# A change to a kernel

A Trainium2 kernel in Tile. Each change is traced through the code before it is run; then its result is given, and at the end why.

## The inputs

From the reference program:

~~~python
D_MODEL = 1024
BATCH = 1
SEQ = 512
DEPTH = 2
GRID_W = 64
CTX_LEN = 256
N_MIXERS = 2
N_ATTN_LAYERS = (DEPTH + 1) // 2
N_SSM_LAYERS = DEPTH // 2
EPS = 1e-6
HEAD_DIM = 64
N_HEADS = D_MODEL // HEAD_DIM
N_KV_HEADS = N_HEADS // 4
Q_PER_KV = N_HEADS // N_KV_HEADS
Q_DIM = N_HEADS * HEAD_DIM
QKV_DIM = (N_HEADS + 2 * N_KV_HEADS) * HEAD_DIM
WINDOW = 128
BLOCK = 128
ROPE_FREQS = HEAD_DIM // 4
ROPE_BASE = 10000.0
D_INNER = 2 * D_MODEL
SSM_HEAD_DIM = 64
SSM_HEADS = D_INNER // SSM_HEAD_DIM
SSM_GROUPS = 8
HEADS_PER_GROUP = SSM_HEADS // SSM_GROUPS
D_STATE = 128
D_CONV = 3
CHUNK = 128
CONV_DIM = D_INNER + 2 * SSM_GROUPS * D_STATE
IN_PROJ_DIM = D_INNER + CONV_DIM + 2 * SSM_HEADS
D_FF = ((8 * D_MODEL // 3 + 255) // 256) * 256
kernel_name = "hybrid_swa_ssd_diffusion_trunk"
F32 = jnp.float32
_drawn_inputs = setup_inputs
def setup_inputs(seed: int = 0) -> dict:
    key = jax.random.key(seed)
    ks = jax.random.split(key, 24)
    nrm = lambda k, shape, s: jax.random.normal(k, shape, F32) * s
    dt_init = jnp.exp(jax.random.uniform(ks[16], (N_SSM_LAYERS, 2, SSM_HEADS), F32,
                                         minval=math.log(1e-3), maxval=math.log(1e-1)))
    return {
        "x": nrm(ks[0], (BATCH, SEQ, D_MODEL), 1.0),
        "c": nrm(ks[1], (BATCH, D_MODEL), 1.0),
        "ctx": nrm(ks[2], (BATCH, CTX_LEN, D_MODEL), 1.0),
        "c_ctx": nrm(ks[3], (D_MODEL,), 1.0),
        "ada_w": nrm(ks[4], (DEPTH, D_MODEL, 6 * D_MODEL), 0.5 * D_MODEL ** -0.5),
        "ada_b": nrm(ks[5], (DEPTH, 6 * D_MODEL), 0.01),
        "norm_mix_g": 1.0 + nrm(ks[6], (DEPTH, D_MODEL), 0.05),
        "norm_ffn_g": 1.0 + nrm(ks[7], (DEPTH, D_MODEL), 0.05),
        "attn_w_qkv": nrm(ks[8], (N_ATTN_LAYERS, D_MODEL, QKV_DIM), D_MODEL ** -0.5),
        "attn_w_o": nrm(ks[9], (N_ATTN_LAYERS, Q_DIM, D_MODEL), Q_DIM ** -0.5),
        "attn_sinks": nrm(ks[10], (N_ATTN_LAYERS, N_HEADS), 1.0),
        "ssm_w_in": nrm(ks[11], (N_SSM_LAYERS, D_MODEL, IN_PROJ_DIM), D_MODEL ** -0.5),
        "ssm_conv_w": nrm(ks[12], (N_SSM_LAYERS, D_CONV, CONV_DIM), D_CONV ** -0.5),
        "ssm_conv_b": nrm(ks[13], (N_SSM_LAYERS, CONV_DIM), 0.01),
        "ssm_dt_bias": dt_init + jnp.log(-jnp.expm1(-dt_init)),
        "ssm_A_log": jnp.log(jax.random.uniform(ks[14], (N_SSM_LAYERS, 2, SSM_HEADS), F32, minval=1.0, maxval=16.0)),
        "ssm_D": 1.0 + nrm(ks[15], (N_SSM_LAYERS, SSM_HEADS), 0.1),
        "ssm_norm_g": 1.0 + nrm(ks[17], (N_SSM_LAYERS, D_INNER), 0.05),
        "ssm_w_out": nrm(ks[18], (N_SSM_LAYERS, D_INNER, D_MODEL), D_INNER ** -0.5),
        "ffn_w_gate": nrm(ks[19], (DEPTH, D_MODEL, D_FF), D_MODEL ** -0.5),
        "ffn_w_up": nrm(ks[20], (DEPTH, D_MODEL, D_FF), D_MODEL ** -0.5),
        "ffn_w_down": nrm(ks[21], (DEPTH, D_FF, D_MODEL), D_FF ** -0.5),
        "final_norm_g": 1.0 + nrm(ks[22], (D_MODEL,), 0.05),
    }
def setup_inputs(seed=0):
    import zlib
    import numpy as np
    out = dict(_drawn_inputs(seed))
    spreads = {}
    factors = {'ada_b': 3.406,
     'norm_mix_g': 2.797,
     'attn_sinks': 64.0,
     'ssm_conv_b': 8.0,
     'ssm_D': 44.944,
     'ssm_norm_g': 3.928}
    for name, (base, spread) in spreads.items():
        noise = np.random.default_rng([zlib.crc32(name.encode()), seed]).standard_normal(out[name].shape)
        drawn = base * np.exp(spread * noise) if base else spread * noise
        out[name] = __import__('jax').numpy.asarray(drawn.astype(out[name].dtype))
    for name, factor in factors.items():
        out[name] = (out[name] * factor).astype(out[name].dtype)
    return out
~~~

## The kernel

This version passes the check below. Parts that the changes do not touch are left out, as marked.

~~~python
from contextlib import ExitStack
import numpy as np
import concourse.bass as bass
import concourse.tile as tile
from concourse import mybir
from concourse._compat import with_exitstack
F32 = mybir.dt.float32
F32R = mybir.dt.float32r
AF = mybir.ActivationFunctionType
ALU = mybir.AluOpType
AX = mybir.AxisListType
PSUM = bass.MemoryType.PSUM
P = 128
D = 1024
KT = D // P
L = 512
NL = L // P
C = 256
NC_ = C // P
NT = NL + NC_
# ... lines 21 to 25 left out
G = 8
def shape_consts():
# ... lines 28 to 37 left out
    row, col = np.floor(pos / 64).astype(np.float32), (pos % 64).astype(np.float32)
    inv = (np.float32(10000.0) ** (-np.arange(16, dtype=np.float32) / np.float32(16))).astype(np.float32)
    ang = np.stack([row, col], axis=-1)[:, :, None].astype(np.float32) * inv
# ... lines 41 to 45 left out
class Weights:
# ... lines 47 to 60 left out
    def split(self, ap, gain=None, eng=None):
        nc = self.nc
        t = self.load(ap)
        n = ap.shape[1] * ap.shape[2]
        self.at += self.at % 2
        hi, lo = self.slot(), self.slot()
        if gain is None:
            nc.scalar.copy(out=hi[:, :n], in_=t[:, :n])
            (eng or nc.vector).tensor_tensor(out=lo[:, :n], in0=t[:, :n], in1=hi[:, :n].bitcast(F32), op=ALU.subtract)
        else:
            m = n // ap.shape[1]
            for i in range(ap.shape[1]):
                sl = slice(i * m, (i + 1) * m)
                g = gain[:, i:i + 1]
                nc.scalar.activation(out=hi[:, sl], in_=t[:, sl], func=AF.Copy, scale=g)
                nc.vector.scalar_tensor_tensor(out=lo[:, sl], in0=t[:, sl], scalar=g, in1=hi[:, sl].bitcast(F32),
                                               op0=ALU.mult, op1=ALU.subtract)
        return hi, lo
    def strassen(self, pairs, order, eng):
# ... lines 80 to 84 left out
        def put(i, j, src):
            hi, lo = f[i, j]
            nc.scalar.copy(out=hi, in_=src)
            nc.vector.tensor_tensor(out=lo, in0=src, in1=hi.bitcast(F32), op=ALU.subtract)
# ... lines 89 to 105 left out
def kernel_body(ctx: ExitStack, tc: tile.TileContext, x, c, ctx_in, c_ctx, ada_w, ada_b,
# ... lines 107 to 110 left out
    xs = [x[0, t * P:(t + 1) * P, :] for t in range(NL)] + [ctx_in[0, t * P:(t + 1) * P, :] for t in range(NC_)]
# ... lines 112 to 123 left out
        nc.tensor.matmul(ps, lhsT=ah, rhs=bh, start=start, stop=False)
        nc.tensor.matmul(ps, lhsT=ah, rhs=bl, start=False, stop=False)
        nc.tensor.matmul(ps, lhsT=al, rhs=bh, start=False, stop=stop)
# ... lines 127 to 140 left out
    pt = es_k.enter_context(tc.tile_pool(name="ptK", bufs=1, space=PSUM, reuse_waits="tile"))
    pk = es_k.enter_context(tc.tile_pool(name="pkA", bufs=6, space=PSUM, reuse_waits="tile"))
    with tc.tile_pool(name="init", bufs=1) as ip:
# ... lines 144 to 161 left out
        tp = pk.tile([P, 512], F32, tag="kv", name="tpA")
        nc.tensor.transpose(tp[:, 0:48], rowsA, ident[0:48, 0:48])
        nc.vector.tensor_copy(out=vecA, in_=tp[:, 0:48])
# ... lines 165 to 175 left out
    gates = {(i, j): dram.tile([2, D], F32, name=f"gate_{i}_{j}") for i in range(2) for j in (2, 5)}
    mod = {(i, j): cp.tile([P, 2, 8], F32, name=f"mod_{i}_{j}") for i in range(2) for j in range(6)}
    mod_gain = {(i, 1): gmix[i] for i in range(2)} | {(i, 4): gffn[i] for i in range(2)}
    def ada_steps(layer, ja, jb, ch, pp, slots=None):
        nm = f"{layer}_{ja}_{ch}"
        slots = slots or [(raw, "raw")]
        ps = pp.tile([P, 512], F32, tag="ada", name=f"ada_{nm}")
# ... lines 183 to 200 left out
        tp = ps
        for q in range(4):
            nc.tensor.transpose(tp[:, q * P:(q + 1) * P], sb[:, q * P:(q + 1) * P], ident)
        part = small.tile([P, 4, 2], F32, tag="adap", name=f"adap_{nm}")
        nc.vector.tensor_reduce(out=part, in_=tp.rearrange("p (q g s) -> p q s g", q=4, g=4)[:, :, 0:2, :], axis=AX.X, op=ALU.add)
# ... lines 206 to 222 left out
        for _ in ada_steps(*a):
            pass
    def rms(xt, junk, n, name):
        ss = small.tile([P, 1], F32, tag="ss", name=f"ss_{name}")
        nc.scalar.activation(out=junk, in_=xt, func=AF.Square, accum_out=ss)
# ... lines 228 to 236 left out
    def norm_steps(xt, v, layer, j, dst, name):
        xn = pools["nrm"].tile([P, D], F32, tag="xn", name=f"xn_{name}")
        r = rms(xt, xn, D, name)
        nc.vector.tensor_scalar(out=xn, in0=xt, scalar1=r, scalar2=None, op0=ALU.mult)
        yield
        for hf in range(2):
            ps = psum["c"].tile([P, 512], F32, name=f"ntr_{name}_{hf}")
# ... lines 244 to 262 left out
    def turn_oldest(keep=0):
        if len(lag) > keep:
            for _ in lag.pop(0):
                pass
    def on_pe():
        es = ExitStack()
        es.enter_context(tc.manual_schedule(engines={mybir.EngineType.PE}))
        return es
# ... lines 271 to 280 left out
        def tile(self, shape, dt, tag=None, name=None, bufs=None):
            return self.pool.tile(shape, dt, tag=self.tag, name=name, **self.kw)
    tr_ps = PP(pt, "t")
    def col_unit(w, kk, c0):
        return W.split(w[kk * 256:(kk + 1) * 256, c0:c0 + 512].rearrange("(k p) n -> p k n", p=P))
# ... lines 286 to 295 left out
    def load_x(t):
        xn[t] = early.tile([P, D], F32, name=f"xn0_{t}", bufs=1)
        nc.sync.dma_start(out=xn[t], in_=xs[t])
        sq = early.tile([P, D], F32, tag="sq", name=f"sq0_{t}", bufs=1)
        r = rms(xn[t], sq, D, f"l0_{t}")
        nc.vector.tensor_scalar(out=xn[t], in0=xn[t], scalar1=r, scalar2=None, op0=ALU.mult)
        hh[t] = hp.tile([P, KT, P], F32R, tag="hi", name=f"h0hi_{t}")
        hl[t] = hp.tile([P, KT, P], F32R, tag="lo", name=f"h0lo_{t}")
# ... lines 304 to 366 left out
    es_e.close()
# ... lines 368 to 373 left out
        ps = kvp[t]
# ... lines 375 to 381 left out
    def k_turn(t, pools):
        k0 = (t - NL) * P if t >= NL else C + t * P
        for i, dst in enumerate((kth, ktl)):
            tp = pools[i].tile([P, 512], F32R, tag="t", name=f"ktp_{t}_{i}")
            for g in range(4):
                nc.tensor.transpose(tp[:, g * P:(g + 1) * P], kk_of[t][:, i, g], identr)
            nc.scalar.copy(out=dst[:, :, k0:k0 + P], in_=tp.rearrange("p (g k) -> p g k", g=4).bitcast(F32))
# ... lines 389 to 396 left out
    def q_evac(w):
        t, b = work[w]
        ps = qps.pop(w)
# ... lines 400 to 404 left out
    def q_turn(w, i):
# ... lines 406 to 408 left out
        tp = pt.tile([P, 512], F32R, tag="t", name=f"qtp_{t}_{b}_{i}")
        for r in range(4):
            nc.tensor.transpose(tp[:, r * P:(r + 1) * P], qhl[w][:, 4 * i + r], identr)
        nc.scalar.copy(out=qT[t, b][:, 4 * i:4 * i + 4, :], in_=tp.rearrange("p (g k) -> p g k", g=4).bitcast(F32))
    qw = [col_units(w_qkv[0], 0), col_units(w_qkv[0], 512)]
    work = [(t, b) for t in (4, 5, 0, 1, 2, 3) for b in range(2)]
    es_m = on_pe()
# ... lines 416 to 430 left out
    es_k.close()
    pt = es_a.enter_context(tc.tile_pool(name="ptA", bufs=3, space=PSUM, reuse_waits="tile"))
    tr_ps = PP(pt, "t")
    pg = es_a.enter_context(tc.tile_pool(name="pgA", bufs=3, space=PSUM, reuse_waits="tile"))
    psS = es_a.enter_context(tc.tile_pool(name="psS", bufs=1, space=PSUM, reuse_waits="tile"))
# ... lines 436 to 439 left out
    def scores(t, b, h0, nh):
        q = qT[t, b]
        g = 2 * b + h0 // 4
        nm = f"{t}_{b}_{h0}"
        k_lo, k_hi = max(0, t - 1), min(NL - 1, t + 1)
        n = len(keys_of(t)) * P
        hd = slice(8 * b + h0, 8 * b + h0 + nh)
# ... lines 447 to 449 left out
        if t >= NL:
            S = psS.tile([P, 1024], F32, tag="S", name=f"S_{nm}")
            for r in range(nh):
                for i, kk in enumerate((kth, ktl)):
                    nc.tensor.matmul(S[:, r * C:(r + 1) * C], lhsT=q[:, h0 + r, :], rhs=kk[:, g, 0:C], start=i == 0, stop=i == 1)
            sv = S.rearrange("p (r n) -> p r n", r=nh)
            nc.vector.tensor_reduce(out=mx, in_=sv, axis=AX.X, op=ALU.max)
            nc.scalar.copy(out=pr[:, :, :n], in_=sv)
            yield
        for r in range(nh if t < NL else 0):
            S = psS.tile([P, 1024], F32, tag="S", name=f"S_{nm}_{r}")
            pv = pr[:, r, :n]
            for i, kk in enumerate((kth, ktl)):
                nc.tensor.matmul(S[:, 256:512], lhsT=q[:, h0 + r, :], rhs=kk[:, g, 0:C], start=i == 0, stop=i == 1)
                nc.tensor.matmul(S[:, 512:512 + n - C], lhsT=q[:, h0 + r, :],
                                 rhs=kk[:, g, C + k_lo * P:C + (k_hi + 1) * P], start=i == 0, stop=i == 1)
            sv = S[:, 256:256 + n]
# ... lines 467 to 476 left out
        soft[t, b, h0] = (pr, neg)
        yield
    def weights(t, b, h0, nh):
        pr, neg = soft[t, b, h0]
        nm = f"{t}_{b}_{h0}"
# ... lines 482 to 494 left out
    def values(t, b, h0, nh):
        pr, _ = soft.pop((t, b, h0))
        keys = keys_of(t)
        g = 2 * b + h0 // 4
        nm = f"{t}_{b}_{h0}"
        w = nh * P
        turned = []
        def turn(k0):
            kts = keys[k0:k0 + 4 // nh]
            m = w * len(kts)
            tp = pt.tile([P, 512], F32, tag="t", name=f"ptp_{nm}_{k0}")
            for a in range(len(kts)):
                for r in range(nh):
                    nc.tensor.transpose(tp[:, a * w + r * P:a * w + (r + 1) * P], pr[:, r, (k0 + a) * P:(k0 + a + 1) * P], ident)
            ph = late.tile([P, 512], F32, tag="ph", name=f"ph_{nm}_{k0}", bufs=3)
            evac(ph[:, :m], tp[:, :m])
            turned.append(ph)
        def use(k0):
            if b == 0 and h0 == 0 and k0 == 0:
                oh[t] = hp.tile([P, KT, P], F32R, tag="hi", name=f"ohi_{t}")
                ol[t] = hp.tile([P, KT, P], F32R, tag="lo", name=f"olo_{t}")
            if h0 % 4 == 0 and k0 == 0:
                po[t, g] = pg.tile([P, 512], F32, tag="g", name=f"po_{t}_{g}")
            dst = po[t, g][:, 64 * (h0 % 4):64 * (h0 % 4) + 64 * nh].rearrange("p (a q) -> p a q", q=P)
            ph = turned[k0 * nh // 4]
            for a, kt in enumerate(keys[k0:k0 + 4 // nh]):
                pv = ph[:, w * a:w * a + w].rearrange("p (a e q) -> p e a q", e=2, q=P)
                for e in range(2):
                    nc.tensor.matmul(dst[64 * e:64 * e + 64], lhsT=vt[kt][:, g, :], rhs=pv[:, e], start=k0 + a == 0,
                                     stop=k0 + a == len(keys) - 1)
            if k0 + 4 // nh >= len(keys) and (h0 + nh) % 4 == 0:
                pov = po.pop((t, g))[:, 0:2 * P].rearrange("p (a q) -> p a q", a=2)
# ... lines 527 to 530 left out
        return [lambda k0=k0: turn(k0) for k0 in ks], [lambda k0=k0: use(k0) for k0 in ks]
    seq, first_of = [], []
    for w, (t, b) in enumerate(work):
        nh = 2 if t < NL else 4
        first_of.append(len(seq))
        seq += [(t, b, h0, nh) for h0 in range(0, 8, nh)]
# ... lines 537 to 541 left out
    turns = []
    for w in range(2, len(work)):
        g_ = [(99, -9, lambda k=k, w=w: q_gemm(w, k, pg), w) for k in range(KT)]
        g_[-1] = (99, -9, lambda w=w: (q_gemm(w, KT - 1, pg), q_evac(w)), w)
        fill += g_[:2] + turns + g_[2:]
        turns = [(first_of[w] - (3 if w < 4 else 3), first_of[w - 1] - 2, lambda w=w, i=i: q_turn(w, i), -w) for i in range(2)]
        if w in (6, 7, 9, 10):
            fill += ada_pieces(*adas.pop(0))
    fill += ada_pieces(*adas.pop(0)) + turns
    while adas:
        fill += [(len(seq) - 2,) + f_[1:] for f_ in ada_pieces(*adas.pop(0))]
    owed = [0.0]
    def filler(i, share):
        need = max([(p_ + 1) / (f_[0] - i) if f_[0] > i else 99 for p_, f_ in enumerate(fill)] or [0])
        owed[0] += need * share
        while owed[0] >= 0.5:
            k_ = next((k for k, f_ in enumerate(fill) if f_[1] <= i), None)
            if k_ is None or any(f_[3] and f_[3] < 0 and (fill[k_][3] or 0) + f_[3] >= 2 for f_ in fill[:k_]):
                break
            f_ = fill.pop(k_)
            f_[2]()
            owed[0] -= 1
            if f_[3] is None:
                break
        owed[0] = min(owed[0], 1)
    def fill_now(n):
        for _ in range(n):
            fill.pop(0)[2]()
    for _ in scores(*seq[0]):
# ... lines 571 to 576 left out
    for _ in scores(*seq[1]):
# ... lines 578 to 584 left out
    for i, u in enumerate(seq):
# ... lines 586 to 594 left out
        for f_ in rest:
            f_()
# ... lines 597 to 601 left out
        for f_ in turn[2:]:
            f_()
        filler(i, 1 / 3)
        for f_ in use[1:-1]:
            f_()
        rest = use[-1:]
    for f_ in rest:
        f_()
    for f_ in fill:
        f_[2]()
    es_a.close()
    gp = ctx.enter_context(tc.tile_pool(name="gate", bufs=1, side="right", reuse_waits="tile"))
    es_q = ExitStack()
    hq = es_q.enter_context(tc.tile_pool(name="hQ", bufs=1, side="right", reuse_waits="tile"))
    es_n = ExitStack()
    pools["nrm"] = es_n.enter_context(tc.tile_pool(name="nrm0", bufs=2, side="right", reuse_waits="tile"))
    es_b = ExitStack()
    tb = es_b.enter_context(tc.tile_pool(name="tB", bufs=2, reuse_waits="tile"))
    pm = ctx.enter_context(tc.tile_pool(name="pm", bufs=2, space=PSUM, reuse_waits="tile"))
    psum = {k: PP(pm, k) for k in "abcd"}
    x_mid = dram.tile([NT, P, D], F32, name="x_mid")
# ... lines 623 to 633 left out
    def load_gate(layer, j, n):
        r = []
        for v in range(n):
            t = gp.tile([P, D], F32, tag=f"g{v}", name=f"gate_{layer}_{j}_{v}")
# ... lines 638 to 640 left out
    def add_gated(xt, ps, gate, hf, tmp, name):
# ... lines 642 to 644 left out
        nc.gpsimd.tensor_tensor(out=xt[:, sl], in0=xt[:, sl], in1=g, op=ALU.add)
    class Blocks:
# ... lines 647 to 649 left out
        def col(self, t):
# ... lines 651 to 655 left out
        def put(self, j, ks, src):
            hi, lo = [x_[:, ks] for x_ in self.f[j]]
            nc.scalar.copy(out=hi, in_=src)
            nc.vector.tensor_tensor(out=lo, in0=src, in1=hi.bitcast(F32), op=ALU.subtract)
# ... lines 660 to 679 left out
    h2 = Blocks([[0, 1, 4], [2, 3, 5]], [[hq.tile([P, 4, 384], F32R, name=f"h2_{i}{e}") for e in "hl"] for i in range(4)])
    G1 = load_gate(0, 2, 2)
    wo = [[W.split(w_o[0][kk * 256:(kk + 1) * 256, hf * 512:(hf + 1) * 512].rearrange("(k p) n -> p k n", p=P),
                   eng=nc.gpsimd if kk % 2 else nc.vector) for kk in range(4)] for hf in range(2)]
    x1 = {}
    for t, hf in [(t, hf) for t in (4, 0, 1, 5) for hf in range(2)] + [(t, hf) for hf in range(2) for t in (2, 3)]:
        v = 0 if t < NL else 1
        if hf == 0:
            x1[t] = tb.tile([P, D], F32, tag="x1", name=f"x1_{t}")
            nc.scalar.dma_start(out=x1[t], in_=xs[t])
        ps = psum["ab"[hf]].tile([P, 512], F32, name=f"wo_{t}_{hf}")
# ... lines 691 to 694 left out
        add_gated(x1[t], ps, G1[v], hf, tb, f"o_{t}_{hf}")
        if hf == 1 and t != 3 or hf == 0 and t == 2:
            turn_oldest()
        if hf == 1:
            nc.scalar.dma_start(out=x_mid[t], in_=x1[t])
            norm_later(x1[t], v, 0, 3, h2.dst(t), f"l0f_{t}")
    es_b.close()
    es_o.close()
    es_w.close()
# ... lines 704 to 708 left out
    def ffn(layer, h, extra, acc, xt, gate, es, sections, order, between, up_done, finish, mid):
        nt = len(xt)
# ... lines 711 to 718 left out
        def parts(a, m):
            r = pair(F32R, m)
            for (ah, al), (_, u_) in zip(r, a):
# ... lines 722 to 724 left out
        def up_first():
            a = pair(F32, "f0")
            us = [[[x_.rearrange("p (k n) -> p k n", k=KT) for x_ in W.split(src(w, m))] for w in (ffn_gate, ffn_up)] for m in range(2)]
            for e in range(8):
                y_, x_, i = e // 4, e // 2 % 2, e % 2
                ps = psum["ad"[e % 2]].tile([P, 512], F32, name=f"p_{layer}_{y_}_{x_}_{i}")[:, 0:nh]
# ... lines 731 to 746 left out
        def up_strassen(m):
# ... lines 748 to 750 left out
            for e, (i, j) in enumerate(seq):
                (c11, c12), (c21, c22) = [[a[x_][i][:, s_] for s_ in q] for x_ in range(2)]
                ps = psum["ac"[e % 2]].tile([P, 512], F32, name=f"p_{layer}_{m}_{i}_{j}")[:, 0:nh]
# ... lines 754 to 768 left out
        for si, size in enumerate(sections):
# ... lines 770 to 777 left out
            wd = [W.split(ffn_down[layer][m * P:(m + 1) * P, :].unsqueeze(1)) for m in ms]
# ... lines 779 to 782 left out
            def down(t, hf, i0, i1):
                if i0 == 0:
                    pd[t, hf] = psum["bd"[hf]].tile([P, 512], F32, name=f"pd_{layer}_{si}_{t}_{hf}")
                c0 = h.col(t)
# ... lines 787 to 792 left out
            for t, hf in groups:
# ... lines 794 to 798 left out
                elif si == 0:
# ... lines 800 to 804 left out
    xp = es_x.enter_context(tc.tile_pool(name="xres", bufs=1, reuse_waits="tile"))
    xt = []
    for t in range(NT):
        xt.append(xp.tile([P, D], F32, name=f"y_{t}"))
# ... lines 809 to 811 left out
    def ada_between(m):
        if m == 4:
            G2.extend(load_gate(0, 5, 2))
        if m == 18:
            for e, t in enumerate((4, 5, 0, 1, 2, 3)):
                r = raw.tile([P, D], F32, tag="raw", name=f"xr_{t}")
                nc.sync.dma_start(out=r, in_=x_mid[t])
                nc.gpsimd.tensor_tensor(out=xt[t], in0=xt[t], in1=G2[0 if t < NL else 1], op=ALU.mult)
                nc.vector.tensor_tensor(out=xt[t], in0=xt[t], in1=r, op=ALU.add)
        if m in [1,3,5,7,9,11,13,15,17,19] and chunks:
            ada_chunk(*chunks.pop(0), psum["d"], slots)
    es_t = ExitStack()
    def after_attention(e):
        if e < 2:
            turn_oldest()
        if e == 7:
            es_m[0].close()
    def more():
        es_n.close()
        ht = es_t.enter_context(tc.tile_pool(name="hT", bufs=1, side="right", reuse_waits="tile"))
        tmp = [xt[t][:, 0:768] for t in (5, 4, 3, 2, 1)]
        return ([[ht.tile([P, 4, 384], F32R, name=f"h2_{i}{e}") for e in "hl"] for i in range(4, 7)],
                [t_.rearrange("p (k n) -> p k n", k=2) for t_ in tmp])
    def up_done():
        es_t.close()
        es_q.close()
        pools["hr"] = ctx.enter_context(tc.tile_pool(name="hR", bufs=1, side="right", reuse_waits="tile"))
        pools["gt"] = ctx.enter_context(tc.tile_pool(name="gt", bufs=2, side="right", reuse_waits="tile"))
        pools["hc"] = es_h.enter_context(tc.tile_pool(name="hC", bufs=1, side="right", reuse_waits="tile"))
        pools["nrm"] = es_n1.enter_context(tc.tile_pool(name="nrm", bufs=2, side="right", reuse_waits="tile"))
        es_m[0] = on_pe()
    es_h, es_n1 = ExitStack(), ExitStack()
    hD = []
    def first_norm(t, hf, ps, tf):
        add_gated(xt[t], ps, G2[0 if t < NL else 1], hf, pools["gt"], f"d_0_{t}_{hf}")
# ... lines 847 to 850 left out
        turn_oldest(keep=1)
        for k_ in LA[t]:
            if k_ == "n":
                steps.append(ada_steps(*chunks.pop(0), psum["d"], slots))
            next(steps[-1], None)
        if t < NL:
            nc.scalar.dma_start(out=x_mid[t], in_=xt[t])
        norm_later(xt[t], 0 if t < NL else 1, 1, 0, h_slice(hD, t), f"l1_{t}")
    es_m = [es_m]
    steps = []
    LA = dict(zip((4, 5, 0, 1, 2, 3), "ns,s,ns,s,,".split(",")))
    es_f = ExitStack()
    ffn(0, h2, more, xt, xt, G2, es_f, [2]*9+[4], [4, 5, 0, 1, 2, 3], ada_between, up_done, first_norm, after_attention)
    es_f.close()
    es_x.close()
    es_w.close()
    es_ada.close()
# ... lines 868 to 885 left out
    sp = es_s.enter_context(tc.tile_pool(name="sp", bufs=2, reuse_waits="tile"))
    def dt_step():
        wh, wl = W.split(w_in[0][:, 6144:6208].rearrange("(k p) n -> p k n", p=P))
# ... lines 889 to 894 left out
        for n, hs, off in ((L, hD[0:2], 0), (C, hD[2:4], L)):
            ps = psum["a"].tile([P, 512], F32, name=f"dt_{n}")
# ... lines 897 to 899 left out
        tp = psum["d"].tile([P, 512], F32, name="dtT")
        for t in range(NT):
            nc.tensor.transpose(tp[:, t * 64:(t + 1) * 64], raw_dt[:, t * P:(t + 1) * P], ident[0:64, 0:64])
        nc.vector.tensor_copy(out=xv, in_=tp[:, :m])
# ... lines 904 to 918 left out
        pc = psum["b"].tile([P, 512], F32, name="cum_ps")
# ... lines 920 to 925 left out
        ptot = psum["b"].tile([P, 512], F32, name="tot_ps")
# ... lines 927 to 929 left out
        pe = psum["b"].tile([P, 512], F32, name="end_ps")
        pev = pe[:, 0:384].rearrange("p (t c) -> p t c", t=NT)
        for d in range(2):
            cs_ = slice(32 * d, 32 * d + 32)
            nc.tensor.matmul(pev[:, 0:NL, cs_], lhsT=tri[2 + d], rhs=da[:, 0:NL, cs_], start=True, stop=True)
            for u in range(2):
                t = NL + u
                far = u == d
                nc.tensor.matmul(pev[:, t, cs_], lhsT=tri[2 + d], rhs=da[:, t, cs_], start=True, stop=not far)
                if far:
                    nc.tensor.matmul(pev[:, t, cs_], lhsT=tri[4], rhs=da[:, NL + 1 - u, cs_], start=False, stop=True)
        nc.scalar.activation(out=dtw, in_=pev, func=AF.Exp)
        nc.vector.tensor_tensor(out=dtw, in0=dtw, in1=dt, op=ALU.mult)
        ct = psum["d"].tile([P, 512], F32, name="cumT")
        for t in range(NL):
            nc.tensor.transpose(ct[0:64, t * P:(t + 1) * P], cum[:, t, :], ident)
        rows = ta[0:64, 0:L]
        nc.scalar.copy(out=rows, in_=ct[0:64, :])
        nc.sync.dma_start(out=cum_rows.rearrange("d h n -> (d h) n"), in_=rows)
    def fm_unit(c0):
        wh, wl = W.split(w_in[0][:, c0:c0 + P].rearrange("(k p) n -> p k n", p=P))
        return wh.rearrange("p (k n) -> p k n", k=KT), wl.rearrange("p (k n) -> p k n", k=KT)
    def fm_gemm(unit, ctx_part, name):
        n = C if ctx_part else L
        hs = hD[2:4] if ctx_part else hD[0:2]
        ps = psum["a"].tile([P, 512], F32, name=name)
        for k in range(KT):
            mm3(ps[:, :n], unit[0][:, k, :], unit[1][:, k, :], hs[0][:, k, :], hs[1][:, k, :], k == 0, k == KT - 1)
        return ps
    def conv(ps, n, f, dst):
        u = sp.tile([P, 512], F32, tag="u", name=f"u_{f}_{n}")
        nc.scalar.copy(out=u[:, :n], in_=ps[:, :n])
        ps = u
        nc.scalar.activation(out=dst, in_=ps[:, :n], func=AF.Identity, bias=conv_bias[:, f:f + 1], scale=conv_taps[1][:, f:f + 1])
        nc.vector.scalar_tensor_tensor(out=dst[:, 1:n], in0=ps[:, 0:n - 1], scalar=conv_taps[0][:, f:f + 1], in1=dst[:, 1:n],
                                       op0=ALU.mult, op1=ALU.add)
        nc.vector.scalar_tensor_tensor(out=dst[:, 0:n - 1], in0=ps[:, 1:n], scalar=conv_taps[2][:, f:f + 1], in1=dst[:, 0:n - 1],
                                       op0=ALU.mult, op1=ALU.add)
        nc.scalar.activation(out=dst, in_=dst, func=AF.Silu)
    def project(g):
        r = {}
        r["xt"] = sp.tile([P, NL, 256], F32, tag="xt", name=f"xt_{g}")
        r["xc"] = sp.tile([P, NC_, 256], F32, tag="xc", name=f"xc_{g}")
        r["bt"] = sp.tile([P, NL, P], F32, tag="bt", name=f"bt_{g}")
        r["bc"] = sp.tile([P, NC_, P], F32, tag="bc", name=f"bc_{g}")
        r["B"] = sp.tile([P, L], F32, tag="B", name=f"B_{g}")
        r["C"] = sp.tile([P, L], F32, tag="C", name=f"C_{g}")
        r["z"] = sp.tile([P, NL, 256], F32, tag="z", name=f"z_{g}")
        units = {}
        def unit_of(c0):
            if c0 not in units:
# ... lines 981 to 987 stand in the diff
        def x_gemm(i):
            m = 2 * g + i
            xf = sp.tile([P, L], F32, tag="xf", name=f"xf_{g}_{i}")
            conv(fm_gemm(unit_of(DIN + m * P), False, f"px_{g}_{i}"), L, m, xf)
            return lambda: to_rows(xf, NL, r["xt"][:, :, i * P:(i + 1) * P], f"xT_{g}_{i}", nc.vector.tensor_copy)
        def xc_gemm(i):
            m = 2 * g + i
            xcf = sp.tile([P, C], F32, tag="xcf", name=f"xcf_{g}_{i}")
            conv(fm_gemm(unit_of(DIN + m * P), True, f"pxc_{g}_{i}"), C, m, xcf)
            return lambda: to_rows(xcf, NC_, r["xc"][:, :, i * P:(i + 1) * P], f"xcT_{g}_{i}", nc.scalar.copy)
        def b_gemm():
            conv(fm_gemm(unit_of(2 * DIN + g * P), False, f"pb_{g}"), L, 16 + g, r["B"])
            return lambda: to_rows(r["B"], NL, r["bt"], f"bT_{g}", nc.scalar.copy)
        def bc_gemm():
# ... lines 1002 to 1015 stand in the diff
            if not zu:
                for i in range(2):
                    zu.append(W.split(w_in[0][i * 512:(i + 1) * 512, g * 256:(g + 1) * 256].rearrange("(k p) n -> p k n", p=P)))
            ps = psum["a"].tile([P, 512], F32, name=f"pz_{g}_{t}")
            hh_, hl_ = h_slice(hD, t)
            for k in range(KT):
                wh, wl = zu[k // 4]
# ... lines 1023 to 1030 stand in the diff
        mh, ml = [], []
        def bc64(ap):
            return ap.unsqueeze(2).broadcast_to([P, 4, 64])
        cb = [sp.tile([P, NL, P], F32, tag=f"cb{d}", name=f"cb_{g}_{d}", bufs=1) for d in range(2)]
        H = sp.tile([P, NL, 2, 256], F32, tag="H", name=f"H_{g}", bufs=1)
        def cb_step():
            ps = psum["b"].tile([P, 512], F32, name=f"cb_ps_{g}")
            for t in range(NL):
                nc.tensor.matmul(ps[:, t * P:(t + 1) * P], lhsT=r["B"][:, t * P:(t + 1) * P], rhs=r["C"][:, t * P:(t + 1) * P],
                                 start=True, stop=True)
            for d in range(2):
                nc.vector.tensor_tensor(out=cb[d], in0=ps.rearrange("p (t i) -> p t i", t=NL),
                                        in1=tri[d].unsqueeze(1).broadcast_to([P, NL, P]), op=ALU.mult)
        def weighted(src, t, dirs, name):
            xw = sp.tile([P, 2, 256], F32, tag="xw", name=name)
            for d in dirs:
# ... lines 1047 to 1057 stand in the diff
            to = t + 1 if d == 0 else t - 1
            dst = H[:, to, d, :]
# ... lines 1060 to 1084 stand in the diff
            e = R[:, 0]
            nc.vector.tensor_tensor(out=e, in0=e, in1=cum[:, :, col:col + 1].broadcast_to([P, NL, P]), op=ALU.subtract)
            for t in range(NL):
                nc.vector.scalar_tensor_tensor(out=e[:, t, :], in0=R[:, 1, t, :], scalar=cum[:, t, 32 + col:33 + col], in1=e[:, t, :],
                                               op0=ALU.subtract, op1=ALU.min)
            nc.scalar.activation(out=e, in_=e, func=AF.Exp)
            w = sp.tile([P, NL, P], F32, tag="w", name=f"w_{g}_{h}")
            nc.gpsimd.tensor_tensor(out=w, in0=cb[0], in1=dt[:, 0:NL, col:col + 1].broadcast_to([P, NL, P]), op=ALU.mult)
            for t in range(NL):
# ... lines 1094 to 1099 stand in the diff
                nc.tensor.matmul(py[:, t, :], lhsT=w[:, t, :], rhs=r["xt"][:, t, hs], start=True, stop=True)
            nc.vector.scalar_tensor_tensor(out=y[:, :, h, :], in0=r["xt"][:, :, hs], scalar=dskip[:, col:col + 1], in1=py,
                                           op0=ALU.mult, op1=ALU.add)
        def out_step(t):
            po = psum["b"].tile([P, 512], F32, name=f"po_{g}_{t}")
            nc.tensor.matmul(po, lhsT=r["C"][:, t * P:(t + 1) * P], rhs=H[:, t].rearrange("p d f -> p (d f)"), start=True, stop=True)
            yo = sp.tile([P, 2, 4, 64], F32, tag="yo", name=f"yo_{g}_{t}")
            pov = po.rearrange("p (d h f) -> p d h f", d=2, h=4)
            ev = ecum[:, t, :].rearrange("p (d c) -> p d c", d=2)[:, :, 4 * g:4 * g + 4].unsqueeze(3).broadcast_to([P, 2, 4, 64])
            nc.vector.tensor_tensor(out=yo, in0=pov, in1=ev, op=ALU.mult)
            yt = y[:, t]
            nc.gpsimd.tensor_tensor(out=yo[:, 0], in0=yo[:, 0], in1=yo[:, 1], op=ALU.add)
            nc.gpsimd.tensor_tensor(out=yt, in0=yt, in1=yo[:, 0], op=ALU.add)
            yf = sp.tile([P, 256], F32, tag="yf", name=f"yf_{g}_{t}")
            nc.vector.tensor_tensor(out=yf, in0=yt.rearrange("p h f -> p (h f)"), in1=r["z"][:, t, :], op=ALU.mult)
# ... lines 1115 to 1124 stand in the diff
        for q in range(2):
            yr = pool.tile([P, 512], F32, name=f"yr_{half}_{t}_{q}")
            c0 = half * D + q * 512
            nc.scalar.dma_start(out=yr, in_=y_mid[t][:, c0:c0 + 512])
            tp = psum[banks].tile([P, 512], F32, name=f"yT_{half}_{t}_{q}")
            for i in range(4):
                nc.tensor.transpose(tp[:, i * P:(i + 1) * P], yr[:, i * P:(i + 1) * P], ident)
            tv = tp.rearrange("p (k n) -> p k n", k=4)
            dh, dl = [x_[:, 4 * q:4 * q + 4, t * P:(t + 1) * P] for x_ in dst]
            nc.scalar.copy(out=dh, in_=tv)
            nc.vector.tensor_tensor(out=dl, in0=tv, in1=dh.bitcast(F32), op=ALU.subtract)
    def wout_units(half, hf):
        return [W.split(w_out[0][kk * 256:(kk + 1) * 256, hf * 512:(hf + 1) * 512].rearrange("(k p) n -> p k n", p=P),
                        gain=gssm[:, 2 * kk:2 * kk + 2]) for kk in range(4 * half, 4 * half + 4)]
    def wout_gemm(half, hf, t, units, src, bank, tmp):
        ps = psum[bank].tile([P, 512], F32, name=f"so_{half}_{t}_{hf}")
        for k in range(KT):
            wh, wl = units[k // 2]
# ... lines 1143 to 1154 stand in the diff
        xt += [x2[:, 0, :], x2[:, 1, :]]
    mine = ssd(G - 1, r)
    yA = h_tiles("yA", False)
    G1 = load_gate(1, 2, 1)
    un = [wout_units(0, 0)]
    for t in range(NL):
# ... lines 1161 to 1168 stand in the diff
    for t in range(2):
        wout_gemm(0, 1, t, un[1], yA, "a", PP(sp, "xf"))
    es_s.close()
    es_w = ExitStack()
    w2 = es_w.enter_context(tc.tile_pool(name="w2b", bufs=4, reuse_waits="tile"))
    W.pools = [w1, w2]
    hx = es_w.enter_context(tc.tile_pool(name="hX", bufs=1, reuse_waits="tile"))
    es_y = ExitStack()
    yp = es_y.enter_context(tc.tile_pool(name="yT", bufs=1, reuse_waits="tile"))
    ty = es_y.enter_context(tc.tile_pool(name="tY", bufs=2, reuse_waits="tile"))
    yB = [yp.tile([P, KT, L], F32R, name=f"yB_{n}") for n in range(2)]
    for t in range(NL):
        y_transposed(1, t, yB, PP(ty, "yr"), "d")
    for t in range(2, NL):
        wout_gemm(0, 1, t, un[1], yA, "a", ty)
    units = [wout_units(1, hf) for hf in range(2)]
    hv = [x_.rearrange("p k n -> p (k n)").rearrange("p (j k n) -> j p k n", j=4, k=4) for x_ in h_tiles("hF", False)]
    hF = Blocks([[0, 1], [2, 3]], [[x_[j] for x_ in hv] for j in range(4)])
    for t in range(NL):
        for hf in range(2):
            wout_gemm(1, hf, t, units[hf], yB, "b", ty)
        turn_oldest()
        norm_later(xt[t], 0, 1, 3, hF.dst(t), f"l1f_{t}")
    es_y.close()
    G2 = load_gate(1, 5, 1)
    es_f = ExitStack()
    xp = es_f.enter_context(tc.tile_pool(name="fgp", bufs=1, reuse_waits="tile"))
    fg = xp.tile([P, D], F32, name="fg")
    nc.scalar.dma_start(out=fg, in_=final_g.partition_broadcast(P))
    outs = {}
    def finish(t, hf, ps, tf):
        sl = slice(hf * 512, hf * 512 + 512)
        if hf == 0:
            outs[t] = tf.tile([P, D], F32, tag="xn", name=f"out_{t}", bufs=2), small.tile([P, 2], F32, tag="fs", name=f"fs_{t}")
        o, ss = outs[t]
        nc.vector.tensor_tensor(out=o[:, sl], in0=ps, in1=G2[0][:, sl], op=ALU.mult)
        nc.vector.tensor_tensor(out=xt[t][:, sl], in0=xt[t][:, sl], in1=o[:, sl], op=ALU.add)
        nc.scalar.activation(out=o[:, sl], in_=xt[t][:, sl], func=AF.Square, accum_out=ss[:, hf:hf + 1])
        nc.gpsimd.tensor_scalar(out=ss[:, hf:hf + 1], in0=ss[:, hf:hf + 1], scalar1=1.0 / D, scalar2=ss[:, 0:1] if hf else EPS,
                                op0=ALU.mult, op1=ALU.add)
        (nc.vector if hf else nc.gpsimd).tensor_tensor(out=xt[t][:, sl], in0=xt[t][:, sl], in1=fg[:, sl], op=ALU.mult)
        if hf == 0:
            return
        rr = small.tile([P, 1], F32, tag="rstd", name=f"rstd_fin_{t}")
        nc.gpsimd.tensor_tensor(out=rr, in0=ss[:, 1:2], in1=half, op=ALU.pow)
        for i in range(2):
            sl = slice(i * 512, i * 512 + 512)
            if i:
                nc.scalar.mul(out=o[:, sl], in_=xt[t][:, sl], mul=rr)
            else:
                nc.vector.tensor_scalar(out=o[:, sl], in0=xt[t][:, sl], scalar1=rr, scalar2=None, op0=ALU.mult)
            (nc.scalar if i and t == NL - 1 else nc.sync).dma_start(out=out[0, t * P:(t + 1) * P, sl], in_=o[:, sl])
    ys = []
    def after_ssm(e):
        if e == 1:
            turn_oldest()
    def more1():
        es_n1.close()
        yp1 = es_f.enter_context(tc.tile_pool(name="y1", bufs=1, side="right", reuse_waits="tile"))
        ys.extend(yp1.tile([P, D], F32, name=f"ys_{t}") for t in range(NL))
        tmp = [ys[t][:, c0:c0 + 512].rearrange("p (k n) -> p k n", k=2) for t, c0 in ((3, 0), (3, 512), (2, 0), (2, 512), (1, 0))]
        return [[hx.tile([P, 4, L // 2], F32R, name=f"hF_{i}{e}") for e in "hl"] for i in range(4, 7)], tmp
    def settle(m):
        if m == 18:
            for t in range(NL):
                nc.gpsimd.tensor_tensor(out=ys[t], in0=ys[t], in1=G2[0], op=ALU.mult)
                nc.vector.tensor_tensor(out=xt[t], in0=xt[t], in1=ys[t], op=ALU.add)
    ffn(1, hF, more1, ys, xt, G2, es_f, [2]*9+[4], [0, 1, 2, 3], settle, lambda: es_m.__setitem__(0, on_pe()), finish, after_ssm)
    es_m[0].close()
    es_f.close()
    es_w.close()
    es_h.close()
# ... lines 1241 to 1243 left out
def kernel(**inputs):
# ... lines 1245 to 1249 left out
    named += list(zip(("const_base", "const_att", "const_ssm"), shape_consts()))
    for name, a in named:
        arrays[f"in_{name}_dram"] = a
        args.append(nc.dram_tensor(f"in_{name}_dram", a.shape, mybir.dt.from_np(a.dtype), kind="ExternalInput").ap())
    args.append(nc.dram_tensor("out_0_dram", (1, L, D), F32, kind="ExternalOutput").ap())
# ... lines 1255 to 1258 left out
~~~

## The check

Each version is built for the chip and then run in the instruction-level simulator with its race detector on. The run must end, and the outputs must be finite and agree with the reference within bounds. A version can fail by a data race, a semaphore race, a deadlock, NaN or inf, wrong values, a read of memory that it has not written, or a refusal by the build. The simulator fills memory that was never written with NaN and refuses most reads of bytes that still belong to an earlier tile. Tile gives a tile its slot at its first write; tiles of one tag take their slots in the order in which the code first writes them, while other ready work may be reordered; a deadlock over slots is found when the kernel is built. The race detector takes semaphore waits and drains, with what follows from them, as order. Queue order serves between TensorE's matmuls and transposes, except in the row-tile case below; on another engine it does not order a compute instruction's write after an earlier compute instruction's read, whatever the distance. It also counts as data races, when nothing orders them, two engines on one PSUM bank and 32-partition quadrant, reads included; two matmuls from different row tiles of one tiling mode into one bank and quadrant; and two Pool instructions in which different Q7 cores both read or both write the same 16 partitions, the cores being counted from each operand's start partition. A wait on an engine's compute instruction covers its earlier compute instructions. Most reads of SBUF or PSUM bytes last written under another tensor's name are refused, padding included.

## Change 1, to the kernel above

~~~diff
--- before.py
+++ after.py
@@ -981,7 +981,7 @@
                 units[c0] = fm_unit(c0)
             return units[c0]
         def to_rows(src, n, dst, name, eng):
-            tp = psum["d"].tile([P, 512], F32, name=name)
+            tp = psum["c"].tile([P, 512], F32, name=name)
             for t in range(n):
                 nc.tensor.transpose(tp[:, t * P:(t + 1) * P], src[:, t * P:(t + 1) * P], ident)
             eng(out=dst, in_=tp[:, 0:n * P].rearrange("p (t f) -> p t f", t=n))
@@ -1002,14 +1002,7 @@
             xcf = sp.tile([P, C], F32, tag="xcf", name=f"bcf_{g}")
             conv(fm_gemm(unit_of(2 * DIN + g * P), True, f"pbc_{g}"), C, 16 + g, xcf)
             return lambda: to_rows(xcf, NC_, r["bc"], f"bcT_{g}", nc.scalar.copy)
-        def both(lat, con):
-            for f_ in [lat(), con()]:
-                f_()
-        def x_step(i):
-            both(lambda: x_gemm(i), lambda: xc_gemm(i))
-        def b_step():
-            both(b_gemm, bc_gemm)
-        def c_step():
+        def c_gemm():
             conv(fm_gemm(fm_unit(2 * DIN + 1024 + g * P), False, f"pcc_{g}"), L, 24 + g, r["C"])
         zu = []
         def z_step(t):
@@ -1023,8 +1016,10 @@
                 sl = slice((k % 4) * 256, (k % 4) * 256 + 256)
                 mm3(ps[:, 0:256], hh_[:, k, :], hl_[:, k, :], wh[:, sl], wl[:, sl], k == 0, k == KT - 1)
             nc.scalar.activation(out=r["z"][:, t, :], in_=ps[:, 0:256], func=AF.Silu)
-        steps = [lambda: x_step(0), lambda: x_step(1), b_step, c_step] + [lambda t=t: z_step(t) for t in range(NL)]
-        r["alone"] = [lambda: x_gemm(0)(), lambda: x_gemm(1)(), lambda: b_gemm()(), lambda: xc_gemm(0)(), lambda: xc_gemm(1)(), lambda: bc_gemm()()]
+        steps = {"x0": lambda: x_gemm(0), "x1": lambda: x_gemm(1), "k0": lambda: xc_gemm(0), "k1": lambda: xc_gemm(1),
+                 "b": b_gemm, "bc": bc_gemm, "c": c_gemm} | {f"z{t}": lambda t=t: z_step(t) for t in range(NL)}
+        r["alone"] = [lambda: x_gemm(0)(), lambda: x_gemm(1)(), lambda: b_gemm()(), lambda: xc_gemm(0)(), lambda: xc_gemm(1)(), lambda: bc_gemm()(),
+                      c_gemm] + [lambda t=t: z_step(t) for t in range(NL)]
         return r, steps
     def ssd(g, r):
         hd = slice(4 * g, 4 * g + 4)
@@ -1047,11 +1042,14 @@
                 nc.gpsimd.tensor_tensor(out=xw[:, d].rearrange("p (h f) -> p h f", h=4), in0=src.rearrange("p (h f) -> p h f", h=4),
                                         in1=bc64(dtw[:, t, 32 * d + 4 * g:32 * d + 4 * g + 4]), op=ALU.mult)
             return xw
+        wt = {}
+        def ctx_weigh():
+            for u in range(NC_):
+                wt[NL + u] = weighted(r["xc"][:, u, :], NL + u, (0, 1), f"xwc_{g}_{u}")
         def ctx_step():
             ps = psum["b"].tile([P, 512], F32, name=f"hc_{g}")
             for u in range(NC_):
-                xw = weighted(r["xc"][:, u, :], NL + u, (0, 1), f"xwc_{g}_{u}")
-                nc.tensor.matmul(ps, lhsT=r["bc"][:, u, :], rhs=xw.rearrange("p d f -> p (d f)"), start=u == 0, stop=u == NC_ - 1)
+                nc.tensor.matmul(ps, lhsT=r["bc"][:, u, :], rhs=wt[NL + u].rearrange("p d f -> p (d f)"), start=u == 0, stop=u == NC_ - 1)
             nc.scalar.copy(out=H[:, 0, 0, :], in_=ps[:, 0:256])
             nc.scalar.copy(out=H[:, NL - 1, 1, :], in_=ps[:, 256:512])
         def advance(ps_half, t, d):
@@ -1060,25 +1058,21 @@
             nc.gpsimd.tensor_tensor(out=dst.rearrange("p (h f) -> p h f", h=4), in0=H[:, t, d, :].rearrange("p (h f) -> p h f", h=4),
                                     in1=bc64(dec[:, t, 32 * d + 4 * g:32 * d + 4 * g + 4]), op=ALU.mult)
             nc.vector.tensor_tensor(out=dst, in0=ps_half, in1=dst, op=ALU.add)
-        def state_step():
-            S = {}
-            for t in (0, 3, 1, 2):
-                dirs = (0,) if t == 0 else (1,) if t == NL - 1 else (0, 1)
-                xw = weighted(r["xt"][:, t, :], t, dirs, f"xw_{g}_{t}")
-                lo, hi = 256 * dirs[0], 256 * dirs[-1] + 256
-                ps = psum["b"].tile([P, 512], F32, name=f"st_{g}_{t}")
-                nc.tensor.matmul(ps[:, lo:hi], lhsT=r["bt"][:, t, :], rhs=xw.rearrange("p d f -> p (d f)")[:, lo:hi], start=True, stop=True)
-                S[t] = ps
-                if t == 0:
-                    advance(ps[:, 0:256], 0, 0)
-                elif t == 3:
-                    advance(ps[:, 256:512], 3, 1)
-            advance(S[1][:, 0:256], 1, 0)
-            advance(S[2][:, 256:512], 2, 1)
-            advance(S[2][:, 0:256], 2, 0)
-            advance(S[1][:, 256:512], 1, 1)
+        dirs_of = {0: (0,), 1: (0, 1), 2: (0, 1), 3: (1,)}
+        S = {}
+        def state_weigh(*ts):
+            for t in ts:
+                wt[t] = weighted(r["xt"][:, t, :], t, dirs_of[t], f"xw_{g}_{t}")
+        def state_step(*ts):
+            for t in ts:
+                lo, hi = 256 * dirs_of[t][0], 256 * dirs_of[t][-1] + 256
+                S[t] = psum["b"].tile([P, 512], F32, name=f"st_{g}_{t}")
+                nc.tensor.matmul(S[t][:, lo:hi], lhsT=r["bt"][:, t, :], rhs=wt[t].rearrange("p d f -> p (d f)")[:, lo:hi], start=True, stop=True)
+            for t, d in ((0, 0), (3, 1)) if 0 in ts else ((1, 0), (2, 1), (2, 0), (1, 1)):
+                advance(S[t][:, 256 * d:256 * d + 256], t, d)
         y = sp.tile([P, NL, 4, 64], F32, tag="y", name=f"y_{g}", bufs=1)
-        def head_step(h):
+        ws = {}
+        def head_weigh(h):
             col = 4 * g + h
             R = sp.tile([P, 2, NL, P], F32, tag="R", name=f"R_{g}_{h}", bufs=RB)
             nc.sync.dma_start(out=R.rearrange("p d t i -> p d (t i)"), in_=cum_rows[:, col, :].partition_broadcast(P))
@@ -1094,6 +1088,9 @@
                 nc.vector.scalar_tensor_tensor(out=w[:, t, :], in0=cb[1][:, t, :], scalar=dt[:, t, 32 + col:33 + col],
                                                in1=w[:, t, :], op0=ALU.mult, op1=ALU.add)
             nc.vector.tensor_tensor(out=w, in0=e, in1=w, op=ALU.mult)
+            ws[h] = w
+        def head_step(h):
+            col, w = 4 * g + h, ws[h]
             py = psum["d"].tile([P, 512], F32, name=f"py_{g}_{h}")[:, 0:256].rearrange("p (t f) -> p t f", t=NL)
             hs = slice(h * 64, h * 64 + 64)
             for t in range(NL):
@@ -1115,10 +1112,13 @@
             rr = rms(yf, yo[:, 1].rearrange("p h f -> p (h f)"), 256, f"y_{g}_{t}")
             nc.vector.tensor_scalar(out=yf, in0=yf, scalar1=rr, scalar2=None, op0=ALU.mult)
             nc.scalar.dma_start(out=y_mid[t][:, g * 256:(g + 1) * 256], in_=yf)
-        return [cb_step, ctx_step, state_step] + [lambda h=h: head_step(h) for h in range(4)] + [lambda t=t: out_step(t) for t in range(NL)]
+        return {"cb": cb_step, "xw": ctx_weigh, "X": ctx_step, "w03": lambda: state_weigh(0, 3), "w12": lambda: state_weigh(1, 2),
+                "s03": lambda: state_step(0, 3), "s12": lambda: state_step(1, 2)} | \
+            {f"e{h}": lambda h=h: head_weigh(h) for h in range(4)} | {f"h{h}": lambda h=h: head_step(h) for h in range(4)} | \
+            {f"o{t}": lambda t=t: out_step(t) for t in range(NL)}
     r, steps = project(0)
     es_m[0].close()
-    start = dict(zip("xybpqr3zwuv", r["alone"] + steps[3:])) | {"T": turn_oldest, "D": dt_step}
+    start = dict(zip("xybpqr3zwuv", r["alone"])) | {"T": turn_oldest, "D": dt_step}
     for s_ in "TTzpwquvD3ybxr":
         start[s_]()
     def y_transposed(half, t, dst, pool, banks):
@@ -1143,12 +1143,20 @@
             sl = slice((k % 2) * 512, (k % 2) * 512 + 512)
             mm3(ps, src[0][:, k, t * P:(t + 1) * P], src[1][:, k, t * P:(t + 1) * P], wh[:, sl], wl[:, sl], k == 0, k == KT - 1)
         add_gated(xt[t], ps, G1[0], hf, tmp, f"so_{half}_{t}_{hf}")
+    ROUND = ("cb e0 xw x0 X w03 k0 e1 x1 Tx0 Tk0 s03 w12 k1 h0 e2 s12 b Tx1 Tk1 h1 e3 bc h2 c Tb z0 Tbc h3 z1 o0 o1 z2 o2 z3 o3").split()
     for g in range(G - 1):
+        es_m[0] = on_pe()
         nr, steps = project(g + 1)
-        table = dict(zip("CXSabcdopqr", ssd(g, r))) | dict(zip("0123wxyz", steps))
-        for s_ in "C0Xac2b1Sx3ywdpzoqr":
-            table[s_]()
+        own, turns = ssd(g, r), {}
+        for s_ in ROUND:
+            if s_[0] == "T":
+                turns.pop(s_[1:])()
+            elif s_ in own:
+                own[s_]()
+            else:
+                turns[s_] = steps[s_]()
         r = nr
+        es_m[0].close()
     xt = []
     for n in ("ctx_hi", "ctx_lo"):
         x2 = pools["hc"].tile([P, 2, D], F32, tag=n, name=f"xs_{n}")
@@ -1161,8 +1169,8 @@
         nc.scalar.dma_start(out=xt[t], in_=x_mid[t])
     for t in range(NL):
         y_transposed(0, t, yA, PP(sp, "u"), "a")
-    for s_ in mine:
-        s_()
+    for s_ in "cb xw X e0 h0 e1 h1 w03 s03 w12 s12 e2 h2 e3 h3 o0 o1 o2 o3".split():
+        mine[s_]()
     for t in range(NL):
         wout_gemm(0, 0, t, un[0], yA, "a", PP(sp, "xf"))
     un.append(wout_units(0, 1))
~~~

### Trace

**Step 1. Hunks in order.**
- `to_rows` moves its PSUM tile from tag "d" to tag "c", same shape `[P, 512]` F32.
- `both`, `x_step` and `b_step` go. `c_step` becomes `c_gemm`.
- `steps` becomes a dict, and `r["alone"]` grows from 6 to 11 entries.
- `ctx_step` splits into `ctx_weigh` (tag "xw") and the matmuls (PSUM "b").
- `state_step` splits into `state_weigh(*ts)` and `state_step(*ts)`, with shared dicts `wt`, `S`.
- `head_step` splits into `head_weigh` (tags "R", "w") and `head_step` (PSUM "d", tile `y`), joined by `ws`.
- `ssd` returns a dict, and `start` zips over `r["alone"]`.
- The round loop follows `ROUND` under `on_pe()`. The last group follows its own string.

**Step 2. The start table.** "xybpqr3zwuv" has 11 letters. `r["alone"]` has 6 turned lambdas, then `c_gemm`, then four `z_step`: 11 in all. Letter "3" is `c_gemm` and z, w, u, v are z0 to z3, as `steps[3:]` gave before. `c_gemm` returns nothing and `start[s_]()` calls it once, so nothing calls None.

**Step 3. Does every key in `ROUND` resolve, once each?** Own keys used: cb, xw, X, w03, w12, s03, s12, e0-e3, h0-h3, o0-o3. Step keys used: x0, x1, k0, k1, b, bc, c, z0-z3. T-tokens: Tx0, Tk0, Tx1, Tk1, Tb, Tbc, each after its key. The two key sets are disjoint ("xw" is only in `own`). `turns["c"]` and `turns["z0"]` hold None and are never popped. No unit of work is dropped, so all of `xt`, `xc`, `bt`, `bc`, `B`, `C`, `z` of the next group are written before `r = nr`.

**Step 4. Tag "xw", 2 slots.** `xw` takes slots for u=0 and u=1. `X` reads both: `rhs=wt[NL + u]`. `w03` then takes both slots again for t=0 and t=3, `s03` reads them, `w12` takes them for t=1 and 2, `s12` reads them. Each third writer stands after the reader of the tile it replaces. For t=0 only direction 0 is written, and the matmul reads columns `lo, hi` = 0, 256. For t=3 it reads 256, 512, where direction 1 was written. No unwritten half is read. The last group's order xw X w03 s03 w12 s12 is the same.

**Step 5. Tag "w", 2 slots.** This tile now lives from `e{h}` to `h{h}`. Order: e0, e1, h0, e2, h1, e3, h2, h3. At e2, tiles 0 and 1 are out and h0's four matmuls stand earlier in the code. At e3, h1 stands earlier. The next round's e0 replaces w of h=2, whose reader h2 is past. Would `w` be read before it is complete? `ws[h] = w` follows the final multiply, and the matmul depends on the tile's writes. "R" is written and read wholly inside `head_weigh`, so even one slot suffices whatever `RB` is.

**Step 6. Tags "xf" and "xcf", 2 slots, now held by delayed turns.** "xf": x0, x1, Tx0, Tx1; two live at most, and both freed before the next round's x0. "xcf": k0, Tk0, k1, Tk1, bc, Tbc; the third tile, bc, comes after Tk0. With one more live tile the slot order would cycle, but the maximum is one. "u" is written and consumed inside `conv`.

**Step 7. Weight units.** `unit_of(DIN + m*P)` is made at x0 and used again at k0; x1 and k1 share the next, b and bc the next, then c, then two `zu` splits for z0 to z3. At any token only one `unit_of` unit is pending reuse: k0 precedes x1, k1 precedes b, bc precedes c. The slot code of `Weights` is left out; this sequence holds no unit across another unit's creation.

**Step 8. PSUM tags: "pm" has 2 banks for each of a, b, c, d, 8 banks in total.** "a": x0, x1, k0, z and so on, each evacuated in its own call. "b": cb, hc, st_0, st_3, st_1, st_2, po_0 to po_3. st_1 needs st_0 read, which `advance(S[0]...)` does inside `s03`. The pair st_1, st_2 stays live through four advances, and no other "b" tile is created until `o0`. "c": turned rows only, each evacuated at once. "d": only `py`. Distinct live tiles are in distinct banks. Every matmul group in "b" finishes before another `start=True` in its bank, while st_t, cb_ps and py have single matmuls with start and stop both set. The Trainium skill's page on PSUM says `first_mm` clears bits and not data, so finished columns beside a new start are kept.

**Step 9. The recurrence in `H`.** `X` writes H[:,0,0] and H[:,3,1]. `s03`: advance(0,0) makes H[:,1,0] and advance(3,1) makes H[:,2,1]. `s12`: (1,0) makes H[:,2,0], (2,1) makes H[:,1,1], (2,0) makes H[:,3,0], (1,1) makes H[:,0,1]. Each input exists, and all eight pieces stand before `o0`. The slice `256 * d:256 * d + 256` matches the old halves. The conditional after `in` picks one of two tuples and is valid Python.

**Step 10. One-slot tiles.** `cb` is first written at cb; its predecessor was last read at e3. `H` is first written at X; its predecessor was read at o3 of the prior round. `y` is first written at h0, after the prior o3. Inside a round h3 precedes o0, so `yt` is complete. The two-slot `r` tiles of group g+1 replace those of g-1, last read in the previous round.

**Step 11. Can the fixed TensorE order lock against slots?** Take the earliest unfinished instruction in the code. Steps 4 to 10 show that every tile it could wait for under the tags they treat has all its accesses earlier in the code, hence done; `yo` and `yf` are written and read inside one `out_step` call. Data inputs are earlier too. Code order therefore always progresses, and no cycle exists on the printed lines. The contexts balance: the old one is closed after `project(0)`, each round opens and closes its own, and `ffn(1, ...)` sets a fresh one later.

**Step 12. Engines and races.** No operand changes memory or engine. Pool instructions start at partition 0 as before and see SBUF only, so each core keeps its own partitions. Added waits come from tile tracking; none was written by hand or removed. `head_step` uses `col`, `w`, `hs`, `dskip`, `y`, all bound. The last group's string names all of cb, xw, X, w/s pairs, e, h, o, with each e before its h.

**Step 13. Weighing.** No fault was found. The riskiest change is the longer-lived `w` tile under fixed TensorE order; it is closed by `h0` standing before `e2` and `h1` before `e3` in `ROUND`. The residual doubt is the unprinted slot code and how the manual TensorE region joins the work around it. The forecast is a pass.

Verdict before the run: it passes the check (chance of passing: 87 in 100).

### Result

The version passed the check. It also gave the right result on a Trainium2 chip.

## Why change 1 passed

A near version read memory that it had not written, or went out of bounds:

~~~text
RuntimeError: Attempt to read data for sbuf tensor y_0_9701 (id: 1186) accessed memory that's potentially conflicting with
  - dt_b_9392 (line 890, id: 1161)
~~~

From that version to this one:

~~~diff
--- before.py
+++ after.py
@@ -1144,5 +1144,5 @@
             mm3(ps, src[0][:, k, t * P:(t + 1) * P], src[1][:, k, t * P:(t + 1) * P], wh[:, sl], wl[:, sl], k == 0, k == KT - 1)
         add_gated(xt[t], ps, G1[0], hf, tmp, f"so_{half}_{t}_{hf}")
-    ROUND = ("cb e0 xw x0 X w03 k0 e1 x1 Tx0 Tk0 s03 w12 k1 h0 e2 s12 b Tx1 Tk1 h1 e3 bc c Tb h2 z0 Tbc o0 z1 h3 o1 z2 o2 z3 o3").split()
+    ROUND = ("cb e0 xw x0 X w03 k0 e1 x1 Tx0 Tk0 s03 w12 k1 h0 e2 s12 b Tx1 Tk1 h1 e3 bc h2 c Tb z0 Tbc h3 z1 o0 o1 z2 o2 z3 o3").split()
     for g in range(G - 1):
         es_m[0] = on_pe()
~~~

The rule, from the code: `head_step(h)` writes only `y[:, :, h, :]`, while `out_step(t)` reads all four heads through `yt = y[:, t]`, in `nc.gpsimd.tensor_tensor(out=yt, in0=yt, in1=yo[:, 0], op=ALU.add)`. So `h0` to `h3` must all stand before `o0`. The old list gave this by placing every head step before every out step. The free-form string could lose it, and tile tracking would not restore it, because it follows the written order. Here `Tbc h3 z1 o0` keeps it.

The near version had `z0 Tbc o0 z1 h3 o1`. There `o0` read the columns of head 3 of `y` before `h3` had written them. In the first round those bytes had last been written by another tile, which fits the message: a read of `y_0_9701` meets `dt_b_9392`. The message names the tiles but not the reading instruction, so `o0`'s add is the likely reader. Had that read been allowed, `o0` would have sent block 0 to `y_mid` without head 3's own values, and the later `h3` would have come too late to mend it (not run). The near version also put `c Tb` before `h2`, but `h2` still preceded `o0` there, so that move does not explain the error.

The trace in hindsight. The forecast was right. Step 10 decided it with "Inside a round h3 precedes o0, so `yt` is complete". Step 13 ranked the `w` tile as riskiest, though the near version broke the `y` order instead.

Step 7 is false in "this sequence holds no unit across another unit's creation": `z_step` makes both `zu` splits before its matmuls, so the first is held across the second; the removed code did so too. Step 6 is false in "With one more live tile the slot order would cycle": one more live "xcf" tile makes two, which the two slots hold, as they do for "xf". Steps 7 and 11 rested on left-out slot code and on how the manual TensorE order builds. The passing run settles both doubts for the build, and the chip run gave the right result.

To carry over. When a fixed step list becomes a hand-written interleaving, check that every step writing a part of a tile stands before the first step reading the whole, here all four `h` steps before `o0`. Tracking dependencies in written order does not repair a read placed too early.
